# A change to a kernel

A Trainium2 kernel in Tile for eight cores. Each change is traced through the code before it is run; then its result is given, and at the end why.

## The inputs

From the reference program:

~~~python
D_MODEL = 1024
BATCH = 1
SEQ = 1024
DEPTH = 1
GMLP_WIDTH = D_MODEL
GMLP_GROUPS = 8
GMLP_GROUP_DIM = GMLP_WIDTH // GMLP_GROUPS
GMLP_CHUNK = 128
HGRN_HEADS = 8
HGRN_DK = 128
HGRN_DV = D_MODEL // HGRN_HEADS
HGRN_KEY_WIDTH = HGRN_HEADS * HGRN_DK
HGRN_VAL_WIDTH = HGRN_HEADS * HGRN_DV
HGRN_CHUNK = 64
HGRN_SCALE = HGRN_DK ** -0.5
N_BRANCHES = 2
D_FF = -(-(8 * D_MODEL) // (3 * 256)) * 256
IN_SIZES = (GMLP_WIDTH, GMLP_WIDTH, HGRN_KEY_WIDTH, HGRN_KEY_WIDTH,
            HGRN_VAL_WIDTH, HGRN_VAL_WIDTH, D_MODEL, D_MODEL)
IN_WIDTH = sum(IN_SIZES)
NORM_EPS = 1e-6
kernel_name = "gmlp_hgrn2_gated_hybrid_block"
_drawn_inputs = setup_float32
def setup_float32(seed: int = 0) -> dict:
    key = jax.random.key(0)
    ks = jax.random.split(key, 16)
    f32 = jnp.float32
    def normal(k, shape, scale):
        return jax.random.normal(k, shape, f32) * scale
    return {
        "x": normal(ks[0], (BATCH, SEQ, D_MODEL), 1.0),
        "norm_mix_g": 1.0 + normal(ks[1], (DEPTH, D_MODEL), 0.05),
        "w_in": normal(ks[2], (DEPTH, D_MODEL, IN_WIDTH), D_MODEL ** -0.5),
        "gmlp_ln_g": 1.0 + normal(ks[3], (DEPTH, GMLP_WIDTH), 0.05),
        "gmlp_ln_b": normal(ks[4], (DEPTH, GMLP_WIDTH), 0.02),
        "gmlp_w_s": normal(ks[5], (DEPTH, GMLP_GROUPS, GMLP_CHUNK, GMLP_CHUNK), GMLP_CHUNK ** -0.5),
        "gmlp_b_s": 1.0 + normal(ks[6], (DEPTH, GMLP_GROUPS, GMLP_CHUNK), 0.1),
        "hgrn_lb_table": normal(ks[7], (DEPTH + 1, HGRN_KEY_WIDTH), 0.5),
        "hgrn_norm_g": 1.0 + normal(ks[8], (DEPTH, HGRN_DV * HGRN_HEADS), 0.05),
        "w_branch_a": normal(ks[9], (DEPTH, GMLP_WIDTH, D_MODEL), GMLP_WIDTH ** -0.5),
        "w_branch_b": normal(ks[10], (DEPTH, HGRN_VAL_WIDTH, D_MODEL), HGRN_VAL_WIDTH ** -0.5),
        "w_out": normal(ks[11], (DEPTH, D_MODEL, D_MODEL), D_MODEL ** -0.5),
        "norm_ffn_g": 1.0 + normal(ks[12], (DEPTH, D_MODEL), 0.05),
        "w_gate_up": normal(ks[13], (DEPTH, D_MODEL, 2 * D_FF), D_MODEL ** -0.5),
        "w_down": normal(ks[14], (DEPTH, D_FF, D_MODEL), D_FF ** -0.5),
        "norm_final_g": 1.0 + normal(ks[15], (D_MODEL,), 0.05),
    }
def setup_float32(seed=0):
    import zlib
    import numpy as np
    out = dict(_drawn_inputs(seed))
    spreads = {}
    factors = {'gmlp_ln_g': 4.974,
     'gmlp_ln_b': 24.535,
     'hgrn_norm_g': 3.755,
     'gmlp_b_s': 2.959,
     'norm_ffn_g': 2.784}
    for name, (base, spread) in spreads.items():
        noise = np.random.default_rng([zlib.crc32(name.encode()), seed]).standard_normal(out[name].shape)
        drawn = base * np.exp(spread * noise) if base else spread * noise
        out[name] = __import__('jax').numpy.asarray(drawn.astype(out[name].dtype))
    for name, factor in factors.items():
        out[name] = (out[name] * factor).astype(out[name].dtype)
    return out
def setup_inputs():
    return {k: jnp.asarray(v).astype(jnp.bfloat16) for k, v in setup_float32(0).items()}
~~~

## The kernel

This version passes the check below. Parts that the changes do not touch are left out, as marked.

~~~python
import math
import concourse.bass as bass
import concourse.tile as tile
from concourse import mybir
from concourse.kernels.custom_comms.operand import get_peer_info
from concourse.libnrt import PhysicalAddress, logical_to_physical_core_id
F32 = mybir.dt.float32
BF16 = mybir.dt.bfloat16
ACTF = mybir.ActivationFunctionType
ALU = mybir.AluOpType
ALL = ("core_a", "core_b", "hbm")
EPS = 1e-6
S, D, P = 1024, 1024, 128
NT = S // P
KO = D // P
DFF = 2816
NB = 11
OWN_FIRST = 4
def rank_pa(arm, r):
    base = arm.logical - arm.logical % 8
    return PhysicalAddress.from_phys(logical_to_physical_core_id(base + r, arm.node_id_4), node_id=arm.node_id_4)
def input_shard_spec():
    return {
        "x": (None, ALL, None),
        "gmlp_ln_g": (None, ALL),
        "gmlp_ln_b": (None, ALL),
        "gmlp_w_s": (None, ALL, None, None),
        "gmlp_b_s": (None, ALL, None),
        "hgrn_lb_table": (None, ALL),
        "hgrn_norm_g": (None, ALL),
        "w_down": (None, "hbm", None),
    }
def kernel(tc, ins, outs):
# ... lines 34 to 38 left out
    wb_d = ins["w_branch_b"][0].rearrange("(ko p) n -> p ko n", p=P)
    wo_d = ins["w_out"][0].rearrange("(ko p) n -> p ko n", p=P)
    gu_d = ins["w_gate_up"][0].rearrange("(ko p) (t m n) -> p ko t m n", p=P, t=2, m=2)
    dn_d = ins["w_down"][0].rearrange("(j p) n -> p j n", p=P)
    pid = nc.sync.partition_id()
    par = pid & 1
    def after(inst, on):
        tc.add_manual_dep(inst.ins, on.ins.name,
                          mybir.DependencyInfo(mybir.DependencyClass.Sync, mybir.DependencyReason.DATA),
                          reason="keep the DMA queues short around exchanges")
    from contextlib import ExitStack
    with ExitStack() as es:
        cst = es.enter_context(tc.sbuf_pool(name="cst", bufs=1))
# ... lines 52 to 54 left out
        def mm_ps(shape=(P, 512), dt=F32, name="mm"):
            return pmm.tile(list(shape), dt, name=name, tag="mm", bufs=4)
        def tp_ps(shape=(P, 1024), dt=BF16, name="tp"):
            return pmm.tile(list(shape), dt, name=name, tag="tp", bufs=2)
        def sm_ps(shape=(P, 512), dt=F32, name="sm"):
            return pmm.tile(list(shape), dt, name=name, tag="sm", bufs=2)
        def q8(shape, name):
            return big.tile(list(shape), BF16, name=name, tag="q8", bufs=6)
# ... lines 63 to 65 left out
        xT_mine = [cst.tile([P, 2, P], BF16, name=f"xTm{i}") for i in range(4)]
        st_mine = cst.tile([P, NT, 2], F32, name="st_mine")
        st_all = cst.tile([P, 8, NT, 2], F32, name="st_all")
        gt_mine = cst.tile([P, 8, 256], BF16, name="gt_mine")
        gt_all = cst.tile([P, 8, 256], BF16, name="gt_all")
        aT_mine = cst.tile([P, 8, P], BF16, name="aT_mine")
        aT_all = cst.tile([P, 8, P], BF16, name="aT_all")
        oT_mine = cst.tile([P, 8, P], BF16, name="oT_mine")
        oT_all = cst.tile([P, 8, P], BF16, name="oT_all")
        ET = mybir.EngineType
# ... lines 76 to 78 left out
        cc = es1.enter_context(
            tc.collective(
                replica_groups=[list(range(8))],
                shared_outs=[xTa[0][:], xTa[1][:], st_all[:], gt_all[:], aT_all[:], oT_all[:]],
                sems=8,
            )
# ... lines 85 to 87 left out
        PARTS = [3, 2, 0, 5, 1, 4, 6, 7]
        def wslot(slot):
            return wq[slot // 4][:, :, slot % 4, :]
        def load_w(slot):
            return nc.sync.dma_start(
                out=wslot(slot),
                in_=w_in[:, :, PARTS[slot], bass.ds(pid, 1), :].rearrange("p ko o c -> p ko (o c)"),
            )
        vec = cst.tile([32, P], BF16, name="vec")
        nc.vector.memset(vec[:], 0.0)
        warm = cst.tile([P, 512], BF16, name="warm")
        nc.vector.memset(warm[:], 0.0)
        vecg = cst.tile([8, P], BF16, name="vecg")
        xown = cst.tile([P, D], BF16, name="xown")
        nc.sync.dma_start(out=xown[:, 0:512], in_=x[:, 0:512])
        nc.scalar.dma_start(out=xown[:, 512:1024], in_=x[:, 512:1024])
        dum = cst.tile([P, 1], F32, name="dum")
# ... lines 105 to 109 left out
        wsr = cst.tile([P, P], BF16, name="wsr")
# ... lines 111 to 114 left out
        ident = cst.tile([P, P], BF16, name="ident")
# ... lines 116 to 118 left out
        mhalf = cst.tile([P, NT], F32, name="mhalf")
        nc.gpsimd.memset(mhalf[:], -0.5)
        wps_ = mm_ps()
        def keep_warm(n, cols=512):
            for _ in range(n):
                nc.tensor.matmul(wps_[:, 0:cols], lhsT=warm[:, 0:P], rhs=warm[:, 0:cols], start=True, stop=True)
        def rsqrt(out_t, ms):
            n = out_t.shape[1]
            nc.gpsimd.tensor_tensor(out=out_t[:], in0=ms, in1=mhalf[:, 0:n], op=ALU.pow)
# ... lines 128 to 130 left out
        g_mix = cst.tile([P, 8], F32, name="g_mix")
        ss = cst.tile([P, 2], F32, name="ss")
        sq = s1.tile([P, D], BF16, name="sq")
# ... lines 134 to 136 left out
        rx = cst.tile([P, 1], F32, name="rx")
        nc.scalar.activation(rx[:], ss[:, 0:1], ACTF.Sqrt, bias=ss[:, 1:2])
        nc.vector.tensor_copy(out=g_mix[:], in_=gps[:])
        nc.vector.reciprocal(out=rx[:], in_=rx[:])
        keep_warm(5, 256)
        xs = s1.tile([P, D], BF16, name="xs")
# ... lines 143 to 159 left out
        for i in range(4):
            cc.wait_inc(s_x[i], incs[i], acquire=[xpc[i]])
        vps = tp_ps((P, 32), BF16)
        nc.tensor.transpose(vps[:], vec[:], ident[0:32, 0:32])
        vt = cst.tile([P, 32], F32, name="vt")
# ... lines 165 to 172 left out
        bsr = cst.tile([1, P], BF16, name="bsr")
        after(nc.sync.dma_start(out=bsr[:], in_=ins["gmlp_b_s"][0]), x_done)
        lnb = cst.tile([P, P], BF16, name="lnb")
        after(nc.sync.dma_start(out=lnb[:], in_=ins["gmlp_ln_b"][0:1, :].to_broadcast([P, P])), x_done)
        def load(out, in_, depth=3):
            d = nc.sync.dma_start(out=out, in_=in_)
            after(d, loads[-depth])
            loads.append(d)
            return d
        wa, wb, wo = [wts.tile([P, KO, D], BF16, name=nm) for nm in ("wa", "wb", "wo")]
        for t, src in ((wa, wa_d), (wb, wb_d), (wo, wo_d)):
            for h in range(8):
                load(t[:, h : h + 1, :], src[:, h : h + 1, :])
        fing = cst.tile([P, D], BF16, name="fing")
        load(fing[:], ins["norm_final_g"].rearrange("(o d) -> o d", o=1).to_broadcast([P, D]))
        gus = []
        def load_gu(j, on=None):
            n = 256 if j < 5 else 128
            t = q8((P, KO, 2, n), f"gu{j}")
            for kh in range(2):
                ks = slice(kh * 4, kh * 4 + 4)
                for tt in range(2):
                    d = load(t[:, ks, tt, :],
                             gu_d[:, ks, tt, bass.ds(par, 1), j * 256 : j * 256 + n].rearrange("p k m n -> p k (m n)"), 4 if j < 3 else 2)
                    if on is not None and kh == 0 and tt == 0:
                        after(d, on)
            gus.append(t)
        load_gu(0)
        load_gu(1)
        th = s1.tile([P, S], F32, name="th")
        uT = s1.tile([P, S], BF16, name="uT")
        gs = s1.tile([P, S], BF16, name="gs")
        vg = s1.tile([P, NT, P], BF16, name="vg")
        iv = s1.tile([P, NT, P], BF16, name="iv")
        bst = s1.tile([P, NT, 6], F32, name="bst")
        def proj_k(ps, slot, h, ks):
            for k in ks:
                nc.tensor.matmul(ps[:].rearrange("p (r c) -> p r c", r=4), lhsT=wslot(slot)[:, k, :],
                                 rhs=xpc[k // 2][:, 4 * h : 4 * h + 4, k % 2, :],
                                 start=(k == 0), stop=(k == KO - 1))
        def projT(slot, h):
            ps = mm_ps()
            proj_k(ps, slot, h, range(KO))
            return ps
        def u_half(h):
            ps = projT(2, h)
            nc.scalar.activation(uT[:, h * 512 : h * 512 + 512], ps[:], ACTF.Gelu_apprx_tanh)
        def g_act(h):
            ps = projT(3, h)
            thg = s1.tile([P, 512], F32, name="thg", bufs=2)
            nc.scalar.activation(thg[:], ps[:], ACTF.Tanh, scale=0.5)
            return ps, thg
        def g_mul(h, ps, thg):
            nc.vector.scalar_tensor_tensor(out=gs[:, h * 512 : h * 512 + 512], in0=thg[:], scalar=1.0, in1=ps[:],
                                           op0=ALU.add, op1=ALU.mult)
        def rows(c2, s0):
            ps = mm_ps((P, 2, 256))
            for e in range(2):
                c = 2 * c2 + e
                for k in range(KO):
                    nc.tensor.matmul(ps[:, e, :], lhsT=xpc[k // 2][:, c, k % 2, :],
                                     rhs=wq[1][:, k, s0 : s0 + 2, :],
                                     start=(k == 0), stop=(k == KO - 1))
            return ps
        def v_evac(c2, ps):
            nc.scalar.activation(vg[:, 2 * c2 : 2 * c2 + 2, :], ps[:, :, 0:128], ACTF.Gelu_apprx_tanh)
        def iv_evac(c2, ps):
            nc.vector.tensor_copy(out=iv[:, 2 * c2 : 2 * c2 + 2, :], in_=ps[:, :, 128:256])
        A = s1.tile([P, 16, 64], F32, name="A")
        Dm = s1.tile([P, 16, 64], F32, name="Dm")
        qin = s1.tile([P, S], BF16, name="qin")
        kin = s1.tile([P, S], BF16, name="kin")
        kT = s1.tile([P, NT, P], BF16, name="kT")
        def hgrn_decay(h, lf):
            c8 = slice(h * 8, h * 8 + 8)
            nc.vector.tensor_tensor_scan(out=A[:, c8, :].rearrange("p a b -> p (a b)"),
                                         data0=rst[:].rearrange("p a b -> p (a b)"),
                                         data1=lf[:], initial=0.0, op0=ALU.mult, op1=ALU.add)
            nc.vector.tensor_tensor(out=Dm[:, c8, :], in0=A[:, c8, :],
                                    in1=A[:, c8, 31:32].to_broadcast([P, 8, 64]), op=ALU.subtract)
        def k_half(h):
            kk = s1.tile([P, 512], F32, name="kk", bufs=2)
            nc.gpsimd.tensor_scalar(out=kk[:], in0=th[:, h * 512 : h * 512 + 512], scalar1=nc1[:], scalar2=c1[:],
                                    op0=ALU.mult, op1=ALU.add)
            return kk
        def hgrn_exp(h):
            dmf = Dm[:, h * 8 : h * 8 + 8, :].rearrange("p a b -> p (a b)")
            E2 = s1.tile([P, 512], F32, name="E2", bufs=2)
            nc.scalar.activation(E2[:], dmf, ACTF.Exp, scale=-1.0)
            E1 = s1.tile([P, 512], F32, name="E1", bufs=2)
            nc.scalar.activation(E1[:], dmf, ACTF.Exp, bias=lnsc[:])
            return E1, E2
        def kq_in(h, gates, q):
            sl = slice(h * 512, (h + 1) * 512)
            kk, (E1, E2) = gates
            nc.vector.tensor_tensor(out=kin[:, sl], in0=kk[:], in1=E2[:], op=ALU.mult)
            nc.vector.tensor_tensor(out=qin[:, sl], in0=q[:], in1=E1[:], op=ALU.mult)
        def f_act(h, ps):
            nc.scalar.activation(th[:, h * 512 : h * 512 + 512], ps[:], ACTF.Tanh, scale=0.5)
        def lf_act(h):
            lf = s1.tile([P, 512], F32, name="lf", bufs=2)
            nc.scalar.activation(lf[:], th[:, h * 512 : h * 512 + 512], ACTF.Ln, scale=c1[:], bias=c0[:])
            return lf
        def k_tr(h):
            tp = tp_ps((P, 4, P))
            for c in range(4):
                t0 = (h * 4 + c) * P
                nc.tensor.transpose(tp[:, c, :], kin[:, t0 : t0 + P], ident[:])
            return tp
        def k_ev(h, tp):
            nc.scalar.copy(out=kT[:, h * 4 : h * 4 + 4, :], in_=tp[:])
        def k_t(h):
            k_ev(h, k_tr(h))
        hg05 = cst.tile([P, 1], F32, name="hg05")
        nc.vector.tensor_scalar(out=hg05[:], in0=vt[:, 17:18], scalar1=0.5, scalar2=None, op0=ALU.mult)
        dl = cst.tile([P, 1], F32, name="dl")
        nc.vector.tensor_sub(out=dl[:], in0=vt[:, 18:19], in1=vt[:, 19:20])
        thl = cst.tile([P, 1], F32, name="thl")
        nc.scalar.activation(thl[:], dl[:], ACTF.Tanh, scale=0.5)
        lb = cst.tile([P, 1], F32, name="lb")
        nc.vector.tensor_scalar(out=lb[:], in0=thl[:], scalar1=0.5, scalar2=0.5, op0=ALU.mult, op1=ALU.add)
        c1 = cst.tile([P, 1], F32, name="c1")
        nc.vector.tensor_scalar(out=c1[:], in0=lb[:], scalar1=-0.5, scalar2=0.5, op0=ALU.mult, op1=ALU.add)
        c0 = cst.tile([P, 1], F32, name="c0")
        nc.vector.tensor_add(out=c0[:], in0=lb[:], in1=c1[:])
        nc1 = cst.tile([P, 1], F32, name="nc1")
        nc.vector.tensor_scalar(out=nc1[:], in0=c1[:], scalar1=-1.0, scalar2=None, op0=ALU.mult)
        epst = cst.tile([P, 1], F32, name="epst")
        nc.vector.memset(epst[:], EPS)
        lnsc = cst.tile([P, 1], F32, name="lnsc")
        nc.vector.memset(lnsc[:], -0.5 * math.log(128.0))
        rst = cst.tile([P, 8, 64], F32, name="rst")
        nc.vector.memset(rst[:], 1.0)
        nc.vector.memset(rst[:, :, 0:1], 0.0)
        scT = [cst.tile([P, 4, P], BF16, name=f"scT{h}") for h in range(2)]
        nc.vector.memset(scT[0][:], 0.0)
        nc.vector.memset(scT[1][:], 0.0)
        ones = cst.tile([P, P], BF16, name="ones")
        nc.gpsimd.memset(ones[:], 1.0)
        msk_f = cst.tile([P, P], F32, name="msk_f")
# ... lines 313 to 316 left out
        msk = cst.tile([P, 4, P], mybir.dt.uint8, name="msk")
# ... lines 318 to 321 left out
        wsT0 = cst.tile([P, P], BF16, name="wsT0")
        nc.vector.tensor_copy(out=wsT0[:], in_=wps[:])
        wsT = cst.tile([P, P], BF16, name="wsT")
# ... lines 325 to 348 left out
        gexp = cst.tile([P, 16], F32, name="gexp")
        nc.vector.tensor_copy(out=gexp[:], in_=Dm[:, :, 63])
        nc.vector.tensor_add(out=gexp[:, 0:15], in0=gexp[:, 0:15], in1=A[:, 1:16, 31])
        gl = cst.tile([P, 16], F32, name="gl")
# ... lines 353 to 364 left out
        def p_mm(g):
            pp = [sm_ps((P, 4, P)) for _ in range(2)]
            for c in range(8 * g, min(8 * g + 8, 15)):
                b, r0 = c // 2, (c % 2) * 64
                nc.tensor.matmul(pp[c % 2][:, b % 4, :], lhsT=kT[r0 : r0 + 64, b, :], rhs=iv[r0 : r0 + 64, b, :],
                                 start=True, stop=True)
            return pp
        def chain(g, pp, between=()):
            between = list(between)
            for c in range(8 * g, min(8 * g + 8, 15)):
                pc = pp[c % 2][:, (c // 2) % 4, :]
                Vn = s1.tile([P, P], F32, name="V", bufs=4)
# ... lines 377 to 382 left out
                U = s1.tile([P, P], BF16, name="U", bufs=15)
# ... lines 384 to 391 left out
        def scores(h):
            sc = mm_ps((P, 4, P))
            for c in range(4):
                t0 = (h * 4 + c) * P
                nc.tensor.matmul(sc[:, c, :], lhsT=kin[:, t0 : t0 + P], rhs=qin[:, t0 : t0 + P],
                                 start=True, stop=True)
            nc.vector.copy_predicated(out=scT[h][:], mask=msk[:], data=sc[:])
        def o_mm(h):
# ... lines 400 to 409 left out
            o2 = s1.tile([P, 512], BF16, name="o2", bufs=2)
# ... lines 411 to 429 left out
        scores(1)
        cc.wait_inc(s_st, inc, acquire=[st_all[:]])
        m2 = s1.tile([P, 8, NT], F32, name="m2")
        mu = s1.tile([P, NT], F32, name="mu")
        ex = s1.tile([P, NT], F32, name="ex")
        mm_ = s1.tile([P, NT], F32, name="mm_")
        var = s1.tile([P, NT], F32, name="var")
        rv = s1.tile([P, NT], F32, name="rv")
# ... lines 438 to 454 left out
        Cc = cst.tile([P, 1, P], F32, name="Cc")
# ... lines 456 to 458 left out
        def gate_half(t, h):
            ps = projT(6 + t, h)
            thgt = s1.tile([P, 4, P], F32, name="thgt", bufs=2)
            nc.scalar.activation(thgt[:].rearrange("p a b -> p (a b)"), ps[:], ACTF.Tanh, scale=0.5)
            return thgt
        def gate_out(t, h, thgt):
            nc.vector.tensor_scalar(out=gt_mine[:, 4 * h : 4 * h + 4, t * P : (t + 1) * P], in0=thgt[:],
                                    scalar1=0.5, scalar2=0.5, op0=ALU.mult, op1=ALU.add)
        gate0 = gate_half(0, 0)
        vls = []
        for b in range(NT):
            vl = s1.tile([P, P], BF16, name="vl", bufs=8)
# ... lines 471 to 477 left out
        for h in range(2):
# ... lines 479 to 483 left out
            t1 = s1.tile([P, 4, P], F32, name="t1", tag="kk", bufs=2)
# ... lines 485 to 488 left out
        inc = cc.remote_dma_broadcast_einops(aT_all[:], aT_mine[:], remote_sem=s_a, rearrange="R p S c -> S p R c")
        cc.wait_inc(s_a, inc, acquire=[aT_all[:]])
        lts = []
        for h in range(2):
            ssb = tp_ps((P, 512), F32)
            nc.tensor.matmul(ssb[:], lhsT=ones[:], rhs=(o0, o1)[h][1][:], start=True, stop=True)
            lt = s1.tile([P, 512], F32, name="lt", tag="E1", bufs=2)
            nc.scalar.activation(lt[:], ssb[:], ACTF.Ln, scale=1.0 / P, bias=epst[:])
            lts.append(lt)
        for h in range(2):
            sl = slice(h * 512, (h + 1) * 512)
            rs = s1.tile([P, 512], F32, name="rs", tag="E2", bufs=2)
            nc.scalar.activation(rs[:], lts[h][:], ACTF.Exp, scale=-0.5)
            on = s1.tile([P, 512], F32, name="on", tag="lf", bufs=2)
# ... lines 503 to 505 left out
        inc = cc.remote_dma_broadcast_einops(oT_all[:], oT_mine[:], remote_sem=s_o, rearrange="R p S c -> S p R c")
        cc.wait_inc(s_o, inc, acquire=[oT_all[:]])
        gate_out(0, 0, gate0)
        for t, h in ((0, 1), (1, 0), (1, 1)):
# ... lines 510 to 512 left out
        g_sent = cc.last_trigger
        cc.wait_inc(s_gt, inc, acquire=[gt_all[:]])
        es1.close()
        fp = es.enter_context(tc.sbuf_pool(name="fp", bufs=1, reuse_waits="tile"))
        dn = fp.tile([P, NB, D], BF16, name="dn")
        load_gu(2, g_sent)
# ... lines 519 to 521 left out
        hT2 = fp.tile([P, 2, KO, P], BF16, name="hT2")
        r2bc = fp.tile([P, 2, P], F32, name="r2bc")
        part = fp.tile([P, D], BF16, name="part")
        part_in = fp.tile([P, D], BF16, name="part_in")
        y_mine = fp.tile([P, D], BF16, name="y_mine")
        def peer_send(pairs, sems):
            for arm in tc.SwitchCoreId([mybir.EngineType.Pool]):
                inf = get_peer_info(arm.pa, rank_pa(arm, arm.logical % 8 ^ 1))
                for (o, i), sem in zip(pairs, sems):
                    cc.remote_dma(o, i, remote_sem=sem, pid=inf.peer_pid, routing_id=inf.peer_routing_id,
                                  dma_engine_mask=inf.peer_dma_mask)
            for (o, i), sem in zip(pairs, sems):
                cc.wait_inc(sem, 16, acquire=[o])
        mT = fp.tile([P, KO, P], BF16, name="mT")
        x2 = fp.tile([P, D], F32, name="x2")
        x2b = fp.tile([P, KO, P], BF16, name="x2b")
        ident_f = fp.tile([P, P], F32, name="ident_f")
        nc.scalar.copy(out=ident_f[:], in_=ident[:])
        ones_f = fp.tile([P, P], F32, name="ones_f")
        nc.scalar.copy(out=ones_f[:], in_=ones[:])
        def branch(w, src, h):
            ps = mm_ps((P, 4, P))
            for c in range(4):
                o = (4 * h + c) * P
                for r in range(8):
                    nc.tensor.matmul(ps[:, c, :], lhsT=w[:, r, o : o + P], rhs=src[:, r, :],
                                     start=(r == 0), stop=(r == 7))
            return ps
        pas = [branch(wa, aT_all, h) for h in range(2)]
        pbs = [branch(wb, oT_all, h) for h in range(2)]
        y_all = wa
        r3_all = fp.tile([P, 8, 1], F32, name="r3_all")
        nc.gpsimd.memset(r3_all[:], 1.0)
        cc = es.enter_context(tc.collective(
            replica_groups=[list(range(8))],
            shared_outs=[hT2[:], r2bc[:], part_in[:], y_all[:], r3_all[:]], sems=10))
        s_h, s_r, s_p = cc.sems[0:3]
        s_y = cc.sems[3:]
        mas = []
        for h in range(2):
            ma = fp.tile([P, 4, P], F32, name="ma", bufs=2)
# ... lines 563 to 565 left out
        for h in range(2):
            mb = fp.tile([P, 4, P], F32, name="mb", bufs=2)
# ... lines 568 to 577 left out
        sqT = fp.tile([P, KO, P], BF16, name="sqT")
        for h in range(2):
# ... lines 580 to 582 left out
            nc.scalar.activation(sqT[:, hs, :], pos[h][:], ACTF.Square, scale=1.0 / 32.0)
            nc.scalar.copy(out=x2b[:, hs, :], in_=pos[h][:])
        peer_send([(hT2[:, 1], hT2[:, 0])], [s_h])
        ffT = fp.tile([P, NB, 2, P], BF16, name="ffT")
        def gu_mm(ps, j, sides):
            w = gus[j // 2]
            o = (j % 2) * P
            for tt in range(2):
                for k in range(KO):
                    nc.tensor.matmul(ps[:, tt, sides, :], lhsT=w[:, k, tt, o : o + P], rhs=hT2[:, sides, k, :],
                                     start=(k == 0), stop=(k == KO - 1))
        def gu_evac(ps, j, sides):
            n = sides.stop - sides.start
            tg = fp.tile([P, 2, P], F32, name="tg", bufs=2)
            nc.vector.tensor_tensor(out=tg[:, 0:n], in0=ps[:, 0, sides, :], in1=r2bc[:, sides, :], op=ALU.mult)
            nc.scalar.activation(tg[:, 0:n], tg[:, 0:n], ACTF.Silu)
            tu = fp.tile([P, 2, P], F32, name="tu", bufs=2)
            nc.vector.tensor_tensor(out=tu[:, 0:n], in0=ps[:, 1, sides, :], in1=r2bc[:, sides, :], op=ALU.mult)
            return nc.vector.tensor_tensor(out=ffT[:, j, sides, :], in0=tu[:, 0:n], in1=tg[:, 0:n], op=ALU.mult)
        own, peer, both = slice(0, 1), slice(1, 2), slice(0, 2)
        early = [mm_ps((P, 2, 2, P)) for _ in range(OWN_FIRST)]
        def own_k(ks, js):
            for j in js:
                o = (j % 2) * P
                for tt in range(2):
                    for k in ks:
                        nc.tensor.matmul(early[j][:, tt, 0, :], lhsT=gus[j // 2][:, k, tt, o : o + P],
                                         rhs=hT2[:, 0, k, :], start=(k == 0 and tt == 0),
                                         stop=(k == KO - 1 and tt == 1))
# ... lines 612 to 615 left out
        r2 = fp.tile([P, 1], F32, name="r2")
        nc.vector.tensor_scalar(out=r2[:], in0=rs_ps[:], scalar1=EPS, scalar2=None, op0=ALU.add)
        nc.gpsimd.tensor_tensor(out=r2[:], in0=r2[:], in1=mhalf[:, 0:1], op=ALU.pow)
        diag = fp.tile([P, P], F32, name="diag")
# ... lines 620 to 622 left out
        nc.tensor.matmul(rps[:], lhsT=ones_f[:], rhs=diag[:], start=True, stop=True)
        nc.scalar.copy(out=r2bc[:, 0, :], in_=rps[:])
        peer_send([(r2bc[:, 1], r2bc[:, 0])], [s_r])
        own_k(range(4, 8), range(3, OWN_FIRST))
        xps = tp_ps((P, KO, P))
        for k in range(KO):
            nc.tensor.transpose(xps[:, k, :], x2b[:, k, :], ident[:])
        gu_evac(early[0], 0, own)
        own_done = gu_evac(early[1], 1, own)
        gu_evac(early[2], 2, own)
        gu_evac(early[3], 3, own)
        for jj in range(NB):
            d = load(dn[:, jj, :], dn_d[:, jj, :], 4)
            if jj == 0:
                after(d, own_done)
        for j in range(OWN_FIRST):
            gu_mm(early[j], j, peer)
            gu_evac(early[j], j, peer)
            if j == 0:
                nc.scalar.copy(out=x2[:], in_=xps[:].rearrange("p a b -> p (a b)"))
        for j in range(OWN_FIRST, NB):
            ps = mm_ps((P, 2, 2, P))
            gu_mm(ps, j, both)
            gu_evac(ps, j, both)
        pacc = [tp_ps((P, 512), F32) for _ in range(2)]
        for js in (range(0, 9), range(9, NB)):
            for h in range(2):
                for j in js:
                    nc.tensor.matmul(pacc[h][:], lhsT=ffT[:, j, 1, :], rhs=dn[:, j, h * 512 : h * 512 + 512],
                                     start=(j == 0), stop=(j == NB - 1))
        nc.scalar.activation(dum[:], epst[:], ACTF.Sqrt)
        nc.scalar.copy(out=part[:, 0:512], in_=pacc[0][:])
        nc.vector.tensor_copy(out=part[:, 512:1024], in_=pacc[1][:])
        peer_send([(part_in[:], part[:])], [s_p])
        acc = [sm_ps(), sm_ps(), mm_ps(), mm_ps()]
        x3 = x2
        y0 = fp.tile([P, 512], BF16, name="y0")
        xg = fp.tile([P, 256], F32, name="xg")
        ss3 = fp.tile([P, 5], F32, name="ss3")
        pieces = [(0, 512), (512, 256), (768, 128), (896, 128)]
        def x3_piece(i):
            c, n = pieces[i]
            for j in range(NB):
                nc.tensor.matmul(acc[i][:, 0:n], lhsT=ffT[:, j, 0, :], rhs=dn[:, j, c : c + n],
                                 start=(j == 0), stop=(j == NB - 1))
            if i == 0:
                nc.gpsimd.tensor_tensor(out=x2[:, 0:512], in0=x2[:, 0:512], in1=part_in[:, 0:512], op=ALU.add)
                nc.gpsimd.tensor_tensor(out=x2[:, 512:1024], in0=x2[:, 512:1024], in1=part_in[:, 512:1024], op=ALU.add)
            nc.vector.tensor_tensor(out=x3[:, c : c + n], in0=acc[i][:, 0:n],
                                    in1=x2[:, c : c + n], op=ALU.add)
            if i == 3:
                nc.vector.tensor_add(out=ss3[:, 4:5], in0=ss3[:, 4:5], in1=ss3[:, 2:3])
            sq = fp.tile([P, 512], BF16, name="sq2", bufs=2)
            if i < 3:
                nc.scalar.activation(sq[:, 0:n], x3[:, c : c + n], ACTF.Square, scale=1.0 / 32.0,
                                     accum_out=ss3[:, i : i + 1])
            else:
                nc.vector.tensor_tensor_reduce(out=sq[:, 0:n], in0=x3[:, c : c + n], in1=x3[:, c : c + n],
                                               scale=1.0 / D, scalar=ss3[:, 4:5], op0=ALU.mult, op1=ALU.add,
                                               accum_out=ss3[:, 3:4])
        def to_rank0(dst, src, sems, waits):
            for arm in tc.SwitchCoreId([mybir.EngineType.Pool]):
                me = arm.logical % 8
                if me != 0:
                    inf = get_peer_info(arm.pa, rank_pa(arm, 0))
                    for o, i_, sm in zip(dst, src, sems):
                        cc.remote_dma(o(me), i_, remote_sem=sm[me], pid=inf.peer_pid,
                                      routing_id=inf.peer_routing_id, dma_engine_mask=inf.peer_dma_mask)
                else:
                    for sm, lo, hi, o in waits:
                        n = sum(bin(get_peer_info(rank_pa(arm, r), arm.pa).peer_dma_mask).count("1")
                                for r in range(lo, hi))
                        cc.wait_inc(sm, n, acquire=[o])
        DIES = ((1, 4), (4, 8))
        s_y0 = [s_y[0]] * 4 + [s_y[1]] * 4
        s_r3 = [s_y[5]] * 4 + [s_y[6]] * 4
        GROUPS = ((1, 4), (4, 6), (6, 8))
        s_y1 = [None] + [s_y[2 + g] for g, (lo, hi) in enumerate(GROUPS) for _ in range(lo, hi)]
        y0_at = lambda r: y_all[:, r, 0:512]
        y1_at = lambda r: y_all[:, r, 512:1024]
        r3_at = lambda r: r3_all[:, r, :]
        x3_piece(0)
        nc.vector.tensor_tensor(out=y0[:], in0=x3[:, 0:512], in1=fing[:, 0:512], op=ALU.mult)
        to_rank0([y0_at], [y0[:]], [s_y0], [])
        x3_piece(1)
        x3_piece(2)
        nc.vector.tensor_scalar(out=ss3[:, 4:5], in0=ss3[:, 0:1], scalar1=ss3[:, 1:2], scalar2=EPS, op0=ALU.add, op1=ALU.add)
        x3_piece(3)
        r3 = fp.tile([P, 1], F32, name="r3")
        nc.scalar.activation(r3[:], ss3[:, 3:4], ACTF.Sqrt)
        nc.vector.tensor_tensor(out=xg[:], in0=x3[:, 512:768], in1=fing[:, 512:768], op=ALU.mult)
        nc.vector.reciprocal(out=r3[:], in_=r3[:])
        nc.scalar.activation(y_mine[:, 512:768], xg[:], ACTF.Copy, scale=r3[:])
        nc.vector.scalar_tensor_tensor(out=y_mine[:, 768:1024], in0=x3[:, 768:1024], scalar=r3[:], in1=fing[:, 768:1024],
                                       op0=ALU.mult, op1=ALU.mult)
        to_rank0([r3_at, y1_at], [r3[:], y_mine[:, 512:1024]], [s_r3, s_y1],
                 [(s_y0[lo], lo, hi, y_all[:, lo:hi, 0:512]) for lo, hi in DIES]
                 + [(s_r3[lo], lo, hi, r3_all[:, lo:hi, :]) for lo, hi in DIES]
                 + [(s_y1[lo], lo, hi, y_all[:, lo:hi, 512:1024]) for lo, hi in GROUPS])
        nc.scalar.activation(y_mine[:, 0:512], y0[:], ACTF.Copy, scale=r3[:])
        for r in range(1, 8):
            nc.vector.tensor_scalar(out=y0_at(r), in0=y0_at(r), scalar1=r3_at(r), scalar2=None, op0=ALU.mult)
        od = out[0].rearrange("(r p) d -> p r d", p=P)
        with tc.manual_schedule(engines={ET.SP}):
            nc.sync.dma_start(out=od[:, 0, 512:1024], in_=y_mine[:, 512:1024])
            nc.sync.dma_start(out=od[:, 0, 0:512], in_=y_mine[:, 0:512])
            for lo, hi, c in ((1, 4, 0), (1, 4, 512), (4, 6, 0), (6, 8, 0), (4, 6, 512), (6, 8, 512)):
                nc.sync.dma_start(out=od[:, lo:hi, c : c + 512], in_=y_all[:, lo:hi, c : c + 512])
~~~

## The check

Each version is built for the chip and then run in the instruction-level simulator with its race detector on. The run must end, and the outputs must be finite and agree with the reference within bounds. A version can fail by a data race, a semaphore race, a deadlock, NaN or inf, wrong values, a read of memory that it has not written, or a refusal by the build. The simulator fills memory that was never written with NaN and refuses most reads of bytes that still belong to an earlier tile. Tile gives a tile its slot at its first write; tiles of one tag take their slots in the order in which the code first writes them, while other ready work may be reordered; a deadlock over slots is found when the kernel is built.

## Change 1, to the kernel above

~~~diff
--- before.py
+++ after.py
@@ -28,7 +28,8 @@
         "gmlp_b_s": (None, ALL, None),
         "hgrn_lb_table": (None, ALL),
         "hgrn_norm_g": (None, ALL),
-        "w_down": (None, "hbm", None),
+        "w_down": (None, None, "hbm"),
+        "norm_final_g": ("hbm",),
     }
 def kernel(tc, ins, outs):
     nc = tc.nc
@@ -39,7 +40,7 @@
     wb_d = ins["w_branch_b"][0].rearrange("(ko p) n -> p ko n", p=P)
     wo_d = ins["w_out"][0].rearrange("(ko p) n -> p ko n", p=P)
     gu_d = ins["w_gate_up"][0].rearrange("(ko p) (t m n) -> p ko t m n", p=P, t=2, m=2)
-    dn_d = ins["w_down"][0].rearrange("(j p) n -> p j n", p=P)
+    dn_d = ins["w_down"][0].rearrange("(m j p) n -> p m j n", m=2, p=P)
     pid = nc.sync.partition_id()
     par = pid & 1
     def after(inst, on):
@@ -183,8 +184,8 @@
         for t, src in ((wa, wa_d), (wb, wb_d), (wo, wo_d)):
             for h in range(8):
                 load(t[:, h : h + 1, :], src[:, h : h + 1, :])
-        fing = cst.tile([P, D], BF16, name="fing")
-        load(fing[:], ins["norm_final_g"].rearrange("(o d) -> o d", o=1).to_broadcast([P, D]))
+        fing = cst.tile([P, 512], BF16, name="fing")
+        load(fing[:], ins["norm_final_g"].rearrange("(o d) -> o d", o=1).to_broadcast([P, 512]))
         gus = []
         def load_gu(j, on=None):
             n = 256 if j < 5 else 128
@@ -514,26 +515,26 @@
         cc.wait_inc(s_gt, inc, acquire=[gt_all[:]])
         es1.close()
         fp = es.enter_context(tc.sbuf_pool(name="fp", bufs=1, reuse_waits="tile"))
-        dn = fp.tile([P, NB, D], BF16, name="dn")
+        dn = fp.tile([P, 2 * NB, 512], BF16, name="dn")
         load_gu(2, g_sent)
         load_gu(3)
         load_gu(4)
         load_gu(5)
         hT2 = fp.tile([P, 2, KO, P], BF16, name="hT2")
         r2bc = fp.tile([P, 2, P], F32, name="r2bc")
-        part = fp.tile([P, D], BF16, name="part")
-        part_in = fp.tile([P, D], BF16, name="part_in")
-        y_mine = fp.tile([P, D], BF16, name="y_mine")
-        def peer_send(pairs, sems):
+        ffT = fp.tile([P, 2, 2 * NB, P], BF16, name="ffT")
+        xh = fp.tile([P, 2, 4, P], BF16, name="xh")
+        def peer_send(pairs, sem):
             for arm in tc.SwitchCoreId([mybir.EngineType.Pool]):
-                inf = get_peer_info(arm.pa, rank_pa(arm, arm.logical % 8 ^ 1))
-                for (o, i), sem in zip(pairs, sems):
+                me = arm.logical % 8
+                inf = get_peer_info(arm.pa, rank_pa(arm, me ^ 1))
+                for o, i in pairs(me):
                     cc.remote_dma(o, i, remote_sem=sem, pid=inf.peer_pid, routing_id=inf.peer_routing_id,
                                   dma_engine_mask=inf.peer_dma_mask)
-            for (o, i), sem in zip(pairs, sems):
-                cc.wait_inc(sem, 16, acquire=[o])
+            got = [o for o, _ in pairs(0)]
+            cc.wait_inc(sem, 16 * len(got), acquire=got)
         mT = fp.tile([P, KO, P], BF16, name="mT")
-        x2 = fp.tile([P, D], F32, name="x2")
+        x2 = fp.tile([P, 2, 512], F32, name="x2")
         x2b = fp.tile([P, KO, P], BF16, name="x2b")
         ident_f = fp.tile([P, P], F32, name="ident_f")
         nc.scalar.copy(out=ident_f[:], in_=ident[:])
@@ -549,14 +550,15 @@
             return ps
         pas = [branch(wa, aT_all, h) for h in range(2)]
         pbs = [branch(wb, oT_all, h) for h in range(2)]
-        y_all = wa
-        r3_all = fp.tile([P, 8, 1], F32, name="r3_all")
-        nc.gpsimd.memset(r3_all[:], 1.0)
+        y_all = wa[:].rearrange("p (f q) d -> p f q d", f=2)
+        ss_all = fp.tile([P, 2, 4, 2], F32, name="ss_all")
+        nc.gpsimd.memset(ss_all[:], 1.0)
         cc = es.enter_context(tc.collective(
             replica_groups=[list(range(8))],
-            shared_outs=[hT2[:], r2bc[:], part_in[:], y_all[:], r3_all[:]], sems=10))
-        s_h, s_r, s_p = cc.sems[0:3]
-        s_y = cc.sems[3:]
+            shared_outs=[hT2[:], r2bc[:], ffT[:], xh[:], wa[:], ss_all[:]], sems=10))
+        s_h, s_r, s_x2 = cc.sems[0:3]
+        s_ff = cc.sems[3:6]
+        s_y = cc.sems[6:10]
         mas = []
         for h in range(2):
             ma = fp.tile([P, 4, P], F32, name="ma", bufs=2)
@@ -582,8 +584,7 @@
                                     in1=g_ffn[:, hs].unsqueeze(2).to_broadcast([P, 4, P]), op=ALU.mult)
             nc.scalar.activation(sqT[:, hs, :], pos[h][:], ACTF.Square, scale=1.0 / 32.0)
             nc.scalar.copy(out=x2b[:, hs, :], in_=pos[h][:])
-        peer_send([(hT2[:, 1], hT2[:, 0])], [s_h])
-        ffT = fp.tile([P, NB, 2, P], BF16, name="ffT")
+        peer_send(lambda me: [(hT2[:, 1], hT2[:, 0])], s_h)
         def gu_mm(ps, j, sides):
             w = gus[j // 2]
             o = (j % 2) * P
@@ -598,7 +599,7 @@
             nc.scalar.activation(tg[:, 0:n], tg[:, 0:n], ACTF.Silu)
             tu = fp.tile([P, 2, P], F32, name="tu", bufs=2)
             nc.vector.tensor_tensor(out=tu[:, 0:n], in0=ps[:, 1, sides, :], in1=r2bc[:, sides, :], op=ALU.mult)
-            return nc.vector.tensor_tensor(out=ffT[:, j, sides, :], in0=tu[:, 0:n], in1=tg[:, 0:n], op=ALU.mult)
+            return nc.vector.tensor_tensor(out=ffT[:, sides, j, :], in0=tu[:, 0:n], in1=tg[:, 0:n], op=ALU.mult)
         own, peer, both = slice(0, 1), slice(1, 2), slice(0, 2)
         early = [mm_ps((P, 2, 2, P)) for _ in range(OWN_FIRST)]
         def own_k(ks, js):
@@ -622,109 +623,118 @@
         rps = tp_ps((P, P), F32)
         nc.tensor.matmul(rps[:], lhsT=ones_f[:], rhs=diag[:], start=True, stop=True)
         nc.scalar.copy(out=r2bc[:, 0, :], in_=rps[:])
-        peer_send([(r2bc[:, 1], r2bc[:, 0])], [s_r])
+        peer_send(lambda me: [(r2bc[:, 1], r2bc[:, 0])], s_r)
+        nc.sync.dma_start(out=xh[:, 0], in_=x2b[:, bass.ds(par * 4, 4), :])
+        peer_send(lambda me: [(xh[:, 1], x2b[:, 4 - 4 * (me & 1) : 8 - 4 * (me & 1), :])], s_x2)
         own_k(range(4, 8), range(3, OWN_FIRST))
-        xps = tp_ps((P, KO, P))
-        for k in range(KO):
-            nc.tensor.transpose(xps[:, k, :], x2b[:, k, :], ident[:])
         gu_evac(early[0], 0, own)
         own_done = gu_evac(early[1], 1, own)
         gu_evac(early[2], 2, own)
         gu_evac(early[3], 3, own)
-        for jj in range(NB):
-            d = load(dn[:, jj, :], dn_d[:, jj, :], 4)
-            if jj == 0:
-                after(d, own_done)
+        for m in range(2):
+            for j in range(0, NB, 2):
+                n = min(2, NB - j)
+                d = load(dn[:, m * NB + j : m * NB + j + n, :],
+                         dn_d[:, bass.ds(1 - par if m else par, 1), j : j + n, :].rearrange("p m j n -> p (m j) n"), 3)
+                if m + j == 0:
+                    after(d, own_done)
+        def ff_send(i, a, b):
+            peer_send(lambda me: [(ffT[:, 1 - t, NB + a : NB + b, :], ffT[:, t, a:b, :]) for t in range(2)], s_ff[i])
         for j in range(OWN_FIRST):
             gu_mm(early[j], j, peer)
             gu_evac(early[j], j, peer)
-            if j == 0:
-                nc.scalar.copy(out=x2[:], in_=xps[:].rearrange("p a b -> p (a b)"))
+        ff_send(0, 0, 4)
         for j in range(OWN_FIRST, NB):
             ps = mm_ps((P, 2, 2, P))
             gu_mm(ps, j, both)
             gu_evac(ps, j, both)
-        pacc = [tp_ps((P, 512), F32) for _ in range(2)]
-        for js in (range(0, 9), range(9, NB)):
-            for h in range(2):
-                for j in js:
-                    nc.tensor.matmul(pacc[h][:], lhsT=ffT[:, j, 1, :], rhs=dn[:, j, h * 512 : h * 512 + 512],
-                                     start=(j == 0), stop=(j == NB - 1))
+            if j == 5:
+                xps = tp_ps((P, 2, 4, P))
+                for f in range(2):
+                    for c in range(4):
+                        nc.tensor.transpose(xps[:, f, c, :], xh[:, :, c, f * 64 : f * 64 + 64], ident[:])
+                nc.scalar.copy(out=x2[:].rearrange("p f d -> p (f d)"), in_=xps[:].rearrange("p f c t -> p (f c t)"))
+            if j == 7:
+                ff_send(1, 4, 8)
+        ff_send(2, 8, NB)
         nc.scalar.activation(dum[:], epst[:], ACTF.Sqrt)
-        nc.scalar.copy(out=part[:, 0:512], in_=pacc[0][:])
-        nc.vector.tensor_copy(out=part[:, 512:1024], in_=pacc[1][:])
-        peer_send([(part_in[:], part[:])], [s_p])
-        acc = [sm_ps(), sm_ps(), mm_ps(), mm_ps()]
-        x3 = x2
-        y0 = fp.tile([P, 512], BF16, name="y0")
-        xg = fp.tile([P, 256], F32, name="xg")
-        ss3 = fp.tile([P, 5], F32, name="ss3")
-        pieces = [(0, 512), (512, 256), (768, 128), (896, 128)]
-        def x3_piece(i):
-            c, n = pieces[i]
-            for j in range(NB):
-                nc.tensor.matmul(acc[i][:, 0:n], lhsT=ffT[:, j, 0, :], rhs=dn[:, j, c : c + n],
-                                 start=(j == 0), stop=(j == NB - 1))
-            if i == 0:
-                nc.gpsimd.tensor_tensor(out=x2[:, 0:512], in0=x2[:, 0:512], in1=part_in[:, 0:512], op=ALU.add)
-                nc.gpsimd.tensor_tensor(out=x2[:, 512:1024], in0=x2[:, 512:1024], in1=part_in[:, 512:1024], op=ALU.add)
-            nc.vector.tensor_tensor(out=x3[:, c : c + n], in0=acc[i][:, 0:n],
-                                    in1=x2[:, c : c + n], op=ALU.add)
-            if i == 3:
-                nc.vector.tensor_add(out=ss3[:, 4:5], in0=ss3[:, 4:5], in1=ss3[:, 2:3])
+        x3 = fp.tile([P, 2, 512], F32, name="x3")
+        ym = fp.tile([P, 2, 512], BF16, name="ym")
+        ssm = fp.tile([P, 2], F32, name="ssm")
+        ssp = fp.tile([P, 3], F32, name="ssp")
+        def down(f, acc, c, n):
+            for j in range(2 * NB):
+                nc.tensor.matmul(acc[:, 0:n], lhsT=ffT[:, :, j, f * 64 : f * 64 + 64], rhs=dn[:, j, c : c + n],
+                                 start=(j == 0), stop=(j == 2 * NB - 1))
+            nc.vector.tensor_tensor(out=x3[:, f, c : c + n], in0=acc[:, 0:n], in1=x2[:, f, c : c + n], op=ALU.add)
+        def gain(f, c, n):
+            nc.vector.tensor_tensor(out=ym[:, f, c : c + n], in0=x3[:, f, c : c + n], in1=fing[:, c : c + n], op=ALU.mult)
+        def sum_sq(f, c, n, out_):
             sq = fp.tile([P, 512], BF16, name="sq2", bufs=2)
-            if i < 3:
-                nc.scalar.activation(sq[:, 0:n], x3[:, c : c + n], ACTF.Square, scale=1.0 / 32.0,
-                                     accum_out=ss3[:, i : i + 1])
-            else:
-                nc.vector.tensor_tensor_reduce(out=sq[:, 0:n], in0=x3[:, c : c + n], in1=x3[:, c : c + n],
-                                               scale=1.0 / D, scalar=ss3[:, 4:5], op0=ALU.mult, op1=ALU.add,
-                                               accum_out=ss3[:, 3:4])
-        def to_rank0(dst, src, sems, waits):
+            nc.scalar.activation(sq[:, 0:n], x3[:, f, c : c + n], ACTF.Square, scale=1.0 / 32.0, accum_out=out_)
+        DIES = ((0, 2), (2, 4))
+        def mask_n(arm, rank):
+            return bin(get_peer_info(rank_pa(arm, rank), arm.pa).peer_dma_mask).count("1")
+        def to_rank0(f, c0, c1, with_ss, wait):
             for arm in tc.SwitchCoreId([mybir.EngineType.Pool]):
                 me = arm.logical % 8
+                q, p = me // 2, me % 2
                 if me != 0:
                     inf = get_peer_info(arm.pa, rank_pa(arm, 0))
-                    for o, i_, sm in zip(dst, src, sems):
-                        cc.remote_dma(o(me), i_, remote_sem=sm[me], pid=inf.peer_pid,
+                    parts = [(slice(0, 128), slice(0, 128))] if p == 0 else [(slice(64, 128), slice(0, 64)),
+                                                                             (slice(0, 64), slice(64, 128))]
+                    moves = [(y_all[d, f, q, 512 * p + c0 : 512 * p + c1], ym[o, f, c0:c1]) for d, o in parts]
+                    if with_ss:
+                        moves += [(ss_all[d, f, q, p : p + 1], ssm[o, f : f + 1]) for d, o in parts]
+                    for o, i in moves:
+                        cc.remote_dma(o, i, remote_sem=s_y[2 * f + q // 2], pid=inf.peer_pid,
                                       routing_id=inf.peer_routing_id, dma_engine_mask=inf.peer_dma_mask)
-                else:
-                    for sm, lo, hi, o in waits:
-                        n = sum(bin(get_peer_info(rank_pa(arm, r), arm.pa).peer_dma_mask).count("1")
-                                for r in range(lo, hi))
-                        cc.wait_inc(sm, n, acquire=[o])
-        DIES = ((1, 4), (4, 8))
-        s_y0 = [s_y[0]] * 4 + [s_y[1]] * 4
-        s_r3 = [s_y[5]] * 4 + [s_y[6]] * 4
-        GROUPS = ((1, 4), (4, 6), (6, 8))
-        s_y1 = [None] + [s_y[2 + g] for g, (lo, hi) in enumerate(GROUPS) for _ in range(lo, hi)]
-        y0_at = lambda r: y_all[:, r, 0:512]
-        y1_at = lambda r: y_all[:, r, 512:1024]
-        r3_at = lambda r: r3_all[:, r, :]
-        x3_piece(0)
-        nc.vector.tensor_tensor(out=y0[:], in0=x3[:, 0:512], in1=fing[:, 0:512], op=ALU.mult)
-        to_rank0([y0_at], [y0[:]], [s_y0], [])
-        x3_piece(1)
-        x3_piece(2)
-        nc.vector.tensor_scalar(out=ss3[:, 4:5], in0=ss3[:, 0:1], scalar1=ss3[:, 1:2], scalar2=EPS, op0=ALU.add, op1=ALU.add)
-        x3_piece(3)
-        r3 = fp.tile([P, 1], F32, name="r3")
-        nc.scalar.activation(r3[:], ss3[:, 3:4], ACTF.Sqrt)
-        nc.vector.tensor_tensor(out=xg[:], in0=x3[:, 512:768], in1=fing[:, 512:768], op=ALU.mult)
-        nc.vector.reciprocal(out=r3[:], in_=r3[:])
-        nc.scalar.activation(y_mine[:, 512:768], xg[:], ACTF.Copy, scale=r3[:])
-        nc.vector.scalar_tensor_tensor(out=y_mine[:, 768:1024], in0=x3[:, 768:1024], scalar=r3[:], in1=fing[:, 768:1024],
-                                       op0=ALU.mult, op1=ALU.mult)
-        to_rank0([r3_at, y1_at], [r3[:], y_mine[:, 512:1024]], [s_r3, s_y1],
-                 [(s_y0[lo], lo, hi, y_all[:, lo:hi, 0:512]) for lo, hi in DIES]
-                 + [(s_r3[lo], lo, hi, r3_all[:, lo:hi, :]) for lo, hi in DIES]
-                 + [(s_y1[lo], lo, hi, y_all[:, lo:hi, 512:1024]) for lo, hi in GROUPS])
-        nc.scalar.activation(y_mine[:, 0:512], y0[:], ACTF.Copy, scale=r3[:])
-        for r in range(1, 8):
-            nc.vector.tensor_scalar(out=y0_at(r), in0=y0_at(r), scalar1=r3_at(r), scalar2=None, op0=ALU.mult)
-        od = out[0].rearrange("(r p) d -> p r d", p=P)
+                elif wait is not None:
+                    for die, (lo, hi) in enumerate(DIES):
+                        n = sum((1 + r % 2) * (2 + wait) * mask_n(arm, r) for r in range(max(1, 2 * lo), 2 * hi))
+                        cc.wait_inc(s_y[2 * wait + die], n, acquire=[y_all[:, wait, lo:hi, :], ss_all[:, wait, lo:hi, :]])
+        def finish(f, die, eng):
+            lo, hi = DIES[die]
+            if die == 0:
+                nc.vector.tensor_copy(out=ss_all[:, f, 0, 0:1], in_=ssm[:, f : f + 1])
+            r3 = fp.tile([P, 2], F32, name="r3", bufs=2)
+            nc.vector.tensor_tensor(out=r3[:], in0=ss_all[:, f, lo:hi, 0], in1=ss_all[:, f, lo:hi, 1], op=ALU.add)
+            nc.scalar.activation(r3[:], r3[:], ACTF.Sqrt, bias=epst[:])
+            nc.vector.reciprocal(out=r3[:], in_=r3[:])
+            for q in range(lo, hi):
+                halves = [(slice(0, 512), ym[:, f, :]), (slice(512, 1024), y_all[:, f, q, 512:1024])] if q == 0 else [
+                    (slice(0, 1024), y_all[:, f, q, :])]
+                for cs, src in halves:
+                    if eng[q % 2] is nc.scalar:
+                        nc.scalar.activation(y_all[:, f, q, cs], src, ACTF.Copy, scale=r3[:, q - lo : q - lo + 1])
+                    else:
+                        nc.vector.tensor_scalar(out=y_all[:, f, q, cs], in0=src, scalar1=r3[:, q - lo : q - lo + 1],
+                                                scalar2=None, op0=ALU.mult)
+        down(0, tp_ps((P, 512), F32), 0, 512)
+        gain(0, 0, 512)
+        sum_sq(0, 0, 512, ssm[:, 0:1])
+        to_rank0(0, 0, 512, True, None)
+        down(1, sm_ps(), 0, 256)
+        gain(1, 0, 256)
+        sum_sq(1, 0, 256, ssp[:, 0:1])
+        to_rank0(1, 0, 256, False, 0)
+        finish(0, 0, (nc.vector, nc.vector))
+        down(1, sm_ps(), 256, 128)
+        sum_sq(1, 256, 128, ssp[:, 1:2])
+        gain(1, 256, 128)
+        finish(0, 1, (nc.scalar, nc.scalar))
+        down(1, mm_ps(), 384, 128)
+        gain(1, 384, 128)
+        nc.vector.tensor_add(out=ssp[:, 2:3], in0=ssp[:, 0:1], in1=ssp[:, 1:2])
+        sq = fp.tile([P, 512], BF16, name="sq2", bufs=2)
+        nc.vector.tensor_tensor_reduce(out=sq[:, 0:128], in0=x3[:, 1, 384:512], in1=x3[:, 1, 384:512], scale=1.0 / D,
+                                       scalar=ssp[:, 2:3], op0=ALU.mult, op1=ALU.add, accum_out=ssm[:, 1:2])
+        to_rank0(1, 256, 512, True, 1)
+        finish(1, 0, (nc.vector, nc.scalar))
+        finish(1, 1, (nc.vector, nc.scalar))
+        ov = out[0].rearrange("(q s f t) d -> s f t q d", q=4, s=2, f=2)
         with tc.manual_schedule(engines={ET.SP}):
-            nc.sync.dma_start(out=od[:, 0, 512:1024], in_=y_mine[:, 512:1024])
-            nc.sync.dma_start(out=od[:, 0, 0:512], in_=y_mine[:, 0:512])
-            for lo, hi, c in ((1, 4, 0), (1, 4, 512), (4, 6, 0), (6, 8, 0), (4, 6, 512), (6, 8, 512)):
-                nc.sync.dma_start(out=od[:, lo:hi, c : c + 512], in_=y_all[:, lo:hi, c : c + 512])
+            for f in range(2):
+                for lo, hi in DIES:
+                    for s in range(2):
+                        nc.sync.dma_start(out=ov[s, f][:, lo:hi, :], in_=y_all[64 * s : 64 * s + 64, f, lo:hi, :])
~~~

### Trace

1. The diff in order.
 - Spec: `w_down` is split on columns, [2816, 512] per core; `norm_final_g` is split, [512].
 - `dn_d` becomes `p m j n` with m=2, j=11.
 - `fing` shrinks to [P, 512].
 - `dn` becomes [P, 22, 512]. `ffT` grows to [P, 2, 22, P] and moves up; `xh` is new; `part`, `part_in`, `y_mine` go; `peer_send` takes a function and one semaphore.
 - `x2` becomes [P, 2, 512]; `y_all` is a view of `wa` as f=2, q=4; `ss_all` replaces `r3_all`.
 - The ten semaphores split 3+3+4.
 - `gu_evac` writes `ffT[:, sides, j, :]`.
 - The `x2b` exchange, `dn` loads, `ff_send` and `xps` (tag tp) are new or moved. `pacc` and `x3_piece` give way to `down`, `gain`, `sum_sq`, `to_rank0`, `finish` and the store.

2. Weight halves. `w_gate_up` is still selected by `bass.ds(par, 1)`, so a core of parity p produces hidden rows of half m=p. `dn` block 0 loads row half `par` and block 1 loads `1 - par`. For core 1, `dn[:, 0:11]` holds rows 1408..2815 and `dn[:, 11:22]` rows 0..1407. Local `ffT` j=0..10 is m=par, and received j=11..21 is m=1-par, so the contraction index matches. The old code paired the "hbm" row shard with `par`, so the shard index is the parity, and columns are 512p..512p+511. `fing` has the same half.

3. `dn` load trips: j=0, 2, ..., 10 with n=2 five times, then n=1. The source [P,1,n,512] becomes [P,n,512], and the destination is `m * 11 + j`: 0..10, then 11..21. All 22 rows are written. `load` depth 3 names an existing earlier entry.

4. The ffT exchange. Is the side index right at the receiver? Side 0 is own tokens, side 1 the peer's. `ffT[:, 1 - t, NB + a : NB + b, :]` takes `ffT[:, t, a:b, :]`: the sender's own tokens become the receiver's side 1. Ranges 0:4, 4:8, 8:11 cover 11..21. `ff_send(0)` follows both evacuations of j=0..3, `ff_send(1)` follows j=7, and `ff_send(2)` follows j=10. Remote writes touch only indices from 11 up, local ones only 0..10, so the halves never overlap.

5. Semaphores of `peer_send`. Each send adds 16; `16 * len(got)` is 16 for h, r and x2, and 32 for ff. Each `s_ff[i]` is used once, and the wait asks for the whole total. The Trainium skill's DMA page warns that an intermediate count does not say which bytes landed; a total over both transfers avoids that case.

6. Residual exchange. `xh[:, 0]` takes `x2b` chunks 4*par..4*par+3. The remote part sends chunks `4 - 4 * (me & 1)`: parity 0 sends 4:8, the half its odd peer owns; parity 1 sends 0:4. Both operands are [P,4,P]. The acquire of `xh[:, 1]` and the local DMA are the two writers before `xps` reads. The SP transfer uses `par`, taken from `nc.sync`, on the sync queue.

7. `xps`. For f, c, the input `xh[:, :, c, f*64 : f*64+64]` is [128, 2, 64], giving 128 output partitions ordered (s, t) and 128 columns. The tile is 2*4*128*2 = 2048 bytes, one bank, bf16 in and out. Transposes start their own groups and nothing accumulates. `x2[:, f]` then holds column c*128+d on partition 64*side+t. Is a stationary operand with two free dims legal? The partition comes from dim 0, as the Trainium skill's SBUF page requires, and the later steps are 512 and 1 elements within one row. Printed code has matmul operands with several free dims only as moving data, so builder acceptance is not settled by a line; some risk remains.

8. `down`. The stationary `ffT[:, :, j, f*64:f*64+64]` is [P,2,64] with a step of 2816 elements, below the 16-bit limit, giving partitions (side, t) that match `x2`. First trip j=0 starts, j=10 continues, j=21 stops. Column pieces are 512 for f=0, then 256, 128, 128 for f=1. One PSUM input goes to the vector add. Tiles are tp, sm, sm, mm, one bank each, with earlier tenants of those tags consumed before.

9. The norm. `sum_sq` gives sum/1024 over the half row. For f=1, `ssp[0]+ssp[1]` seeds the `tensor_tensor_reduce` over columns 384..511 with 1/D. `finish` adds the two halves, takes Sqrt with `epst`, and reciprocates: the right rms over 1024 columns. `ssm[:, 1:2]` is written before `to_rank0(1, 256, 512, True, 1)`.

10. `to_rank0` counts. For f=0, an even rank sends y and ss: 2; an odd rank sends 4. For f=1, an even rank sends 1 then 2: 3; an odd rank sends 6. The formula `(1 + r % 2) * (2 + wait)` gives 2, 4, 3, 6. Die 0 sums r=1..3 and die 1 sums r=4..7; `s_y[2 * f + q // 2]` sends ranks 1..3 to the first and 4..7 to the second. Each wait needs every increment of its own semaphore.

11. Layout on rank 0. An odd rank has its own (s=1) tokens on partitions 0..63; the swapped slices put them on 64..127. `ss_all` is swapped alike. `ov` is `(q s f t)`, token 256q+128s+64f+t, and the store reads `y_all[64*s : 64*s+64, f, lo:hi, :]`. The orders agree.

12. Local writes against remote writes on rank 0. Could `finish(0, ...)` touch bytes still arriving for f=1? It reads and writes index f=0 only, and both f=0 waits precede it with acquires over `y_all[:, 0, lo:hi, :]` and `ss_all`. The copy into `ss_all[:, f, 0, 0:1]` falls in the acquired range and is ordered after it; no remote rank targets that word. `y_all[:, f, 0, 0:512]` comes from `ym`, the other half from rank 1. On other ranks these places hold weights and ones, finite. Remote writes into `wa` come after its branch reads because `wa[:]` is a shared out of a collective opened after them; how that readiness is signalled is in the builder.

13. Deadlock. Each Pool order is h, r, x2, ff0, ff1, ff2, then rank 0, send before wait. No send needs data that its peer produces only after waiting for that send. Rank 0's first wait comes after its last `ff_send`, so rank 1 is not starved.

14. Space. Removed: 2048*3 + 1024*2 = 8192, plus 1024 for `fing`. Added: 5632 + 2048 + 4096 + 2048 = 13824. Net is about 4.6 KB, and the total cannot be formed with pool lines left out. Printed `fp` tiles come to about 72 KiB in the area the closed pools free, beside 48 KiB of weights and 48 KiB of q8. That leaves several KiB under 208 on the printed lines.

15. Weighing. No fault was found in indices, counts or ordering. The riskiest new access is the in-place rescale of `y_all` on rank 0 beside arriving remote data, closed by `cc.wait_inc(s_y[2 * wait + die], n, ...)` with matching counts. Remaining doubt is a build refusal over the two-dimensional stationary operand, or space. The forecast is a pass.

Verdict before the run: it passes the check (chance of passing: 75 in 100).

### Result

The version was refused by the build.

~~~text
AssertionError: matmul: the stationary operand (lhsT) lowers to [[1024, 128], [512, 2], [1, 64]], which must be a [K, M] pattern with exactly one free dimension (got 3 dims including the partition dim); slice or rearrange lhsT so its free dims merge (the compiler back end: "RHS AP can only have one free dimension")
~~~

## Trying a fix

Step 7 left open whether a stationary operand may have two free dims, and step 8 used one again. The message's `[[1024, 128], [512, 2], [1, 64]]` is the `xh` transpose: rows of 2*4*128 elements, sides 512 apart, 64 tokens. `down` repeats the slip with `ffT`, sides 2816 apart. Each side needs its own operand.

~~~diff
--- before.py
+++ after.py
@@ -653,5 +653,7 @@
                 for f in range(2):
                     for c in range(4):
-                        nc.tensor.transpose(xps[:, f, c, :], xh[:, :, c, f * 64 : f * 64 + 64], ident[:])
+                        for s in range(2):
+                            nc.tensor.transpose(xps[64 * s : 64 * s + 64, f, c, :],
+                                                xh[:, s, c, f * 64 : f * 64 + 64], ident[:])
                 nc.scalar.copy(out=x2[:].rearrange("p f d -> p (f d)"), in_=xps[:].rearrange("p f c t -> p (f c t)"))
             if j == 7:
@@ -664,7 +666,8 @@
         ssp = fp.tile([P, 3], F32, name="ssp")
         def down(f, acc, c, n):
-            for j in range(2 * NB):
-                nc.tensor.matmul(acc[:, 0:n], lhsT=ffT[:, :, j, f * 64 : f * 64 + 64], rhs=dn[:, j, c : c + n],
-                                 start=(j == 0), stop=(j == 2 * NB - 1))
+            for s in range(2):
+                for j in range(2 * NB):
+                    nc.tensor.matmul(acc[64 * s : 64 * s + 64, 0:n], lhsT=ffT[:, s, j, f * 64 : f * 64 + 64],
+                                     rhs=dn[:, j, c : c + n], start=(j == 0), stop=(j == 2 * NB - 1))
             nc.vector.tensor_tensor(out=x3[:, f, c : c + n], in0=acc[:, 0:n], in1=x2[:, f, c : c + n], op=ALU.add)
         def gain(f, c, n):
~~~

Each stationary slice now has one free dim of 64, and side s lands on partitions 64*s upward, the order the joint operand would have given. The two sums of `down` share a bank but use different quadrants and run one after the other, so neither `start` clears the other's bits. No tile or count changes. The risks are outputs that start at partition 64, and a space or ordering fault hidden behind the refusal. Chance of passing: 66 in 100.

The patched version passed the check.

The pass confirms that 64-column stationary slices build and that their outputs may start at partition 64; the patched version was not run on a chip. The patch cures the fault in both places, though no run tested either hunk alone. It gives up the joint operand: 44 matmuls in place of 22 per `down` call, 16 transposes in place of 8. "Each side needs its own operand" is too strong: tiles that hold the two sides 64 elements apart would merge.

## Why change 1 failed

The rule comes from the message: a stationary operand (`lhsT`) must be a [K, M] pattern with exactly one free dimension, and a transpose's input is such an operand. Two runs of 64 merge into one dimension only where the second starts right after the first. Before the change the kernel kept to one free dimension, with `x2b[:, k, :]` in the transposes and `ffT[:, j, 0, :]` in the down projection.

On a chip. The build refuses this version, so no program exists and nothing reaches a chip.

The trace in hindsight. Step 7 reached the place and asked the right question, then left it as "some risk remains". It leaned on the Trainium skill's rule that partitions come from dim 0, which settles addressing but not how many free dimensions a stationary operand may have. It had itself noted that printed multi-dimensional operands were moving ones: `rhs=xpc[k // 2][:, 4 * h : 4 * h + 4, k % 2, :]` against `lhsT=wslot(slot)[:, k, :]`. That contrast, and steps that do not merge, deserved more weight. Step 8 repeated the slip: on whether the side dimension is allowed, it checked only the 16-bit step limit. Step 15 called the in-place rescale of `y_all` the riskiest new access; that access passed unchanged in the patched version, and the risk that mattered was the stationary operand.

Step 13 argued from waits that hold Pool. By default `cc.wait_inc` executes nothing, so "Rank 0's first wait comes after its last `ff_send`" was no reason.

The space doubt in steps 14 and 15 was no fault: the patched version keeps every tile of the change at its size and builds.

To carry over. When a change gathers rows for a matmul's `lhsT` or a transpose's input by slicing two axes, write out its steps and counts and check that the free dimensions merge into one. A pattern accepted as `rhs` is no evidence for the stationary side.
